# Expert loop: reassigning gate/up chunks to the two operand buffer pairs and merging the tensor engine's completion signals

A Trainium2 kernel in raw Bass, reviewed for correctness before it was run.

## The reference

~~~python
import jax, jax.numpy as jnp
from jax import lax
import numpy as np
D_MODEL = 1024
BATCH = 1
SEQ = 512
DEPTH = 2
DEC_BATCH = 8
DEC_SEQ = 8
PAST_LEN = 4096
PAGE_SIZE = 128
N_META = 16
N_MIXERS = 2
SC_WIDTH = 3
CF_WIDTH = 31
D_SC = D_MODEL
D_CF = D_MODEL
N_GROUPS = 4
EXPERTS_PER_GROUP = 8
N_EXPERTS = N_GROUPS * EXPERTS_PER_GROUP
TOP_K = 2
D_EXPERT = D_MODEL // 4
ALPHA = float((2 * DEPTH) ** 0.25)
BETA = float((8 * DEPTH) ** -0.25)
N_A = (DEPTH + 1) // 2
N_B = DEPTH // 2
LN_EPS = 1e-5
kernel_name = "hybrid_shortconv_conformer_hmoe_step"
def layer_norm(x, g, b):
    xf = x.astype(jnp.float32)
    mu = xf.mean(-1, keepdims=True)
    var = jnp.square(xf - mu).mean(-1, keepdims=True)
    y = (xf - mu) * lax.rsqrt(var + LN_EPS)
    return (y * g.astype(jnp.float32) + b.astype(jnp.float32)).astype(x.dtype)
def causal_dwconv(full, w):
    return lax.conv_general_dilated(
        full, w[:, None, :].astype(full.dtype), window_strides=(1,), padding="VALID",
        dimension_numbers=("NWC", "WIO", "NWC"), feature_group_count=full.shape[-1])
def short_conv_mixer(h, hist, w_in, conv_w, w_out):
    bcv = jnp.einsum("btd,de->bte", h, w_in)
    b_gate, c_gate, v = jnp.split(bcv, 3, axis=-1)
    full = jnp.concatenate([hist.astype(h.dtype), c_gate * v], axis=1)
    conv = causal_dwconv(full, conv_w)
    y = jnp.einsum("btc,cd->btd", b_gate * conv, w_out)
    return y, full[:, -(SC_WIDTH - 1):]
def conformer_conv_mixer(h, hist, w1, b1, conv_w, conv_b, ln_g, ln_b, w2, b2):
    ag = jnp.einsum("btd,de->bte", h, w1) + b1
    a, g = jnp.split(ag, 2, axis=-1)
    full = jnp.concatenate([hist.astype(h.dtype), a * jax.nn.sigmoid(g)], axis=1)
    c = causal_dwconv(full, conv_w) + conv_b
    c = jax.nn.silu(layer_norm(c, ln_g, ln_b))
    y = jnp.einsum("btc,cd->btd", c, w2) + b2
    return y, full[:, -(CF_WIDTH - 1):]
def hierarchical_moe(h, rg_w, rg_b, re_w, re_b, w_gate, w_up, w_down):
    bsz, t, d = h.shape
    x = h.reshape(-1, d)
    glog = (x @ rg_w + rg_b).astype(jnp.float32)
    gprob = jax.nn.softmax(glog, axis=-1)
    gp, gidx = lax.top_k(gprob, 1)
    elog = (x @ re_w + re_b).astype(jnp.float32).reshape(-1, N_GROUPS, EXPERTS_PER_GROUP)
    sel = jnp.take_along_axis(elog, gidx[:, :, None], axis=1)[:, 0]
    eprob = jax.nn.softmax(sel, axis=-1)
    ew, eidx = lax.top_k(eprob, TOP_K)
    ew = ew / ew.sum(-1, keepdims=True)
    in_group = jnp.einsum("nk,nke->ne", ew, jax.nn.one_hot(eidx, EXPERTS_PER_GROUP, dtype=jnp.float32))
    grp = gp * jax.nn.one_hot(gidx[:, 0], N_GROUPS, dtype=jnp.float32)
    gate = (grp[:, :, None] * in_group[:, None, :]).reshape(-1, N_EXPERTS).astype(h.dtype)
    hid = jax.nn.silu(jnp.einsum("nd,edf->nef", x, w_gate)) * jnp.einsum("nd,edf->nef", x, w_up)
    out = jnp.einsum("nef,efd->nd", hid * gate[:, :, None], w_down)
    return out.reshape(bsz, t, d)
def run_trunk(h, st_a, st_b, sc_w_in, sc_conv_w, sc_w_out, cf_w_pw1, cf_b_pw1, cf_conv_w,
              cf_conv_b, cf_ln_g, cf_ln_b, cf_w_pw2, cf_b_pw2, ln1_g, ln1_b, ln2_g, ln2_b,
              rt_group_w, rt_group_b, rt_expert_w, rt_expert_b, moe_w_gate, moe_w_up, moe_w_down):
    new_a, new_b = [], []
    ia, ib = 0, 0
    for i in range(DEPTH):
        if i % N_MIXERS == 0:
            m, s = short_conv_mixer(h, st_a[ia], sc_w_in[ia], sc_conv_w[ia], sc_w_out[ia])
            new_a.append(s)
            ia += 1
        else:
            m, s = conformer_conv_mixer(h, st_b[ib], cf_w_pw1[ib], cf_b_pw1[ib], cf_conv_w[ib],
                                        cf_conv_b[ib], cf_ln_g[ib], cf_ln_b[ib], cf_w_pw2[ib], cf_b_pw2[ib])
            new_b.append(s)
            ib += 1
        h = layer_norm(ALPHA * h + m, ln1_g[i], ln1_b[i])
        f = hierarchical_moe(h, rt_group_w[i], rt_group_b[i], rt_expert_w[i], rt_expert_b[i],
                             moe_w_gate[i], moe_w_up[i], moe_w_down[i])
        h = layer_norm(ALPHA * h + f, ln2_g[i], ln2_b[i])
    return h, jnp.stack(new_a), jnp.stack(new_b)
def setup_inputs(seed: int = 0) -> dict:
    key = jax.random.key(seed)
    ks = jax.random.split(key, 32)
    f32 = jnp.float32
    nrm = lambda k, shape, s: jax.random.normal(k, shape, f32) * s
    d, F = D_MODEL, D_EXPERT
    return {
        "x_prompt": nrm(ks[0], (BATCH, SEQ, d), 1.0),
        "x_sample": nrm(ks[1], (DEC_BATCH, DEC_SEQ, d), 1.0),
        "state_conv_a": nrm(ks[2], (N_A, DEC_BATCH, SC_WIDTH - 1, D_SC), 1.0),
        "state_conv_b": nrm(ks[3], (N_B, DEC_BATCH, CF_WIDTH - 1, D_CF), 1.0),
        "meta_tokens": nrm(ks[4], (N_META, d), 1.0),
        "sc_w_in": nrm(ks[5], (N_A, d, 3 * D_SC), d ** -0.5),
        "sc_conv_w": nrm(ks[6], (N_A, SC_WIDTH, D_SC), SC_WIDTH ** -0.5),
        "sc_w_out": nrm(ks[7], (N_A, D_SC, d), BETA * D_SC ** -0.5),
        "cf_w_pw1": nrm(ks[8], (N_B, d, 2 * D_CF), d ** -0.5),
        "cf_b_pw1": nrm(ks[9], (N_B, 2 * D_CF), 0.02),
        "cf_conv_w": nrm(ks[10], (N_B, CF_WIDTH, D_CF), CF_WIDTH ** -0.5),
        "cf_conv_b": nrm(ks[11], (N_B, D_CF), 0.02),
        "cf_ln_g": 1.0 + nrm(ks[12], (N_B, D_CF), 0.02),
        "cf_ln_b": nrm(ks[13], (N_B, D_CF), 0.02),
        "cf_w_pw2": nrm(ks[14], (N_B, D_CF, d), BETA * D_CF ** -0.5),
        "cf_b_pw2": nrm(ks[15], (N_B, d), 0.02),
        "ln1_g": 1.0 + nrm(ks[16], (DEPTH, d), 0.02),
        "ln1_b": nrm(ks[17], (DEPTH, d), 0.02),
        "ln2_g": 1.0 + nrm(ks[18], (DEPTH, d), 0.02),
        "ln2_b": nrm(ks[19], (DEPTH, d), 0.02),
        "rt_group_w": nrm(ks[20], (DEPTH, d, N_GROUPS), d ** -0.5),
        "rt_group_b": nrm(ks[21], (DEPTH, N_GROUPS), 0.01),
        "rt_expert_w": nrm(ks[22], (DEPTH, d, N_EXPERTS), d ** -0.5),
        "rt_expert_b": nrm(ks[23], (DEPTH, N_EXPERTS), 0.01),
        "moe_w_gate": nrm(ks[24], (DEPTH, N_EXPERTS, d, F), d ** -0.5),
        "moe_w_up": nrm(ks[25], (DEPTH, N_EXPERTS, d, F), d ** -0.5),
        "moe_w_down": nrm(ks[26], (DEPTH, N_EXPERTS, F, d), BETA * F ** -0.5),
    }
def reference(x_prompt, x_sample, state_conv_a, state_conv_b, meta_tokens, sc_w_in, sc_conv_w,
              sc_w_out, cf_w_pw1, cf_b_pw1, cf_conv_w, cf_conv_b, cf_ln_g, cf_ln_b, cf_w_pw2,
              cf_b_pw2, ln1_g, ln1_b, ln2_g, ln2_b, rt_group_w, rt_group_b, rt_expert_w,
              rt_expert_b, moe_w_gate, moe_w_up, moe_w_down):
    weights = (sc_w_in, sc_conv_w, sc_w_out, cf_w_pw1, cf_b_pw1, cf_conv_w, cf_conv_b, cf_ln_g,
               cf_ln_b, cf_w_pw2, cf_b_pw2, ln1_g, ln1_b, ln2_g, ln2_b, rt_group_w, rt_group_b,
               rt_expert_w, rt_expert_b, moe_w_gate, moe_w_up, moe_w_down)
    bsz = x_prompt.shape[0]
    meta = jnp.broadcast_to(meta_tokens.astype(x_prompt.dtype)[None], (bsz, N_META, D_MODEL))
    hp = jnp.concatenate([meta, x_prompt], axis=1)
    zero_a = jnp.zeros((N_A, bsz, SC_WIDTH - 1, D_SC), x_prompt.dtype)
    zero_b = jnp.zeros((N_B, bsz, CF_WIDTH - 1, D_CF), x_prompt.dtype)
    hp, new_a_p, new_b_p = run_trunk(hp, zero_a, zero_b, *weights)
    y_prompt = hp[:, N_META:]
    hs, new_a_s, new_b_s = run_trunk(x_sample, state_conv_a, state_conv_b, *weights)
    return (y_prompt, hs, new_a_p, new_b_p, new_a_s, new_b_s)
_drawn_inputs = setup_inputs
def setup_inputs(seed=0):
    import zlib
    import numpy as np
    out = dict(_drawn_inputs(seed))
    spreads = {}
    factors = {'cf_conv_b': 5.497,
     'cf_ln_g': 17.641,
     'cf_ln_b': 37.373,
     'cf_b_pw2': 16.217,
     'rt_group_b': 114.414,
     'rt_expert_b': 6.693}
    for name, (base, spread) in spreads.items():
        noise = np.random.default_rng([zlib.crc32(name.encode()), seed]).standard_normal(out[name].shape)
        drawn = base * np.exp(spread * noise) if base else spread * noise
        out[name] = __import__('jax').numpy.asarray(drawn.astype(out[name].dtype))
    for name, factor in factors.items():
        out[name] = (out[name] * factor).astype(out[name].dtype)
    return out
~~~

## The kernel before

This version passed the check below.

Parts that the change does not touch are left out, as marked.

~~~python
from contextlib import ExitStack
import concourse.bass as bass
from concourse import mybir
ALU = mybir.AluOpType
ACT = mybir.ActivationFunctionType
F32 = mybir.dt.float32
F32R = mybir.dt.float32r
I32 = mybir.dt.int32
U32 = mybir.dt.uint32
BF16 = mybir.dt.bfloat16
AX = mybir.AxisListType.X
P = 128
BANK = 512
ALPHA = 4.0 ** 0.25
LN_EPS = 1e-5
def build_decoder_step(nc, x_prompt, x_sample, state_a, state_b, meta, sc_w_in, sc_conv_w, sc_w_out,
                       cf_w1, cf_b1, cf_conv_w, cf_conv_b, cf_ln_g, cf_ln_b, cf_w2, cf_b2,
                       ln1_g, ln1_b, ln2_g, ln2_b, rg_w, rg_b, re_w, re_b, w_gate, w_up, w_down,
                       y_prompt, y_sample, new_a_prompt, new_b_prompt, new_a_sample, new_b_sample):
    _, SEQ, D = x_prompt.shape
    NS, DS, _ = x_sample.shape
    META = meta.shape[0]
    DEPTH, E, _, F = w_gate.shape
    G = rg_w.shape[2]
    EG = E // G
    KA, KB = sc_conv_w.shape[1], cf_conv_w.shape[1]
    HA, HB = KA - 1, KB - 1
    NP = META + SEQ
    T = NP + NS * DS
    NT = -(-T // P)
    ROWS = [min(P, T - t * P) for t in range(NT)]
    C = D // P
    HALF = T // 2
    PH = NP - HALF
    assert NP > HALF and NP - (NT - 1) * P == META and T % 2 == 0 and HALF <= BANK
    WA = HA + NP
    LA = WA + NS * (HA + DS)
    WB = HB + NP
    LB = WB + NS * (HB + DS)
    SA = HA + NS * HA
    SB = HB + NS * DS
    PAIRS = 2 * T
    XROWS = PAIRS + P
    TILES = (PAIRS - E) // P + E
    TAB = 48
    assert TILES + 4 <= TAB <= P and PAIRS > 2 * P
    T_EXPERT, T_RAW, T_UPTO, T_LAST = (i * TAB for i in range(4, 8))
    PIECES = ((0, P // 4), (P // 4, P // 2), (P // 2, P))
    MOVED = 16 * len(PIECES)
    COLS = 5
    EARLY = 2
    SLOT = 3 * C * F
    SLOTS = 4
    SHARED = SLOTS - 1
    assert E % SLOTS == 0
    WIN_BLOCKS = 2
    PW_BLOCKS = 3
    DH = D // 2
    with ExitStack() as ctx:
        def sb(name, shape, dt=F32):
            return ctx.enter_context(nc.sbuf_tensor(name, shape, dt))
        def sem(name):
            return ctx.enter_context(nc.semaphore(name))
        ps = ctx.enter_context(nc.psum_tensor("ps", [P, 8, BANK], F32))
        B_TURN, B_RANK, B_LOGIT = 6, 4, 5
        B_GU, B_HIDT, B_Y = 0, 1, 2
        DIAGS = 8
# ... lines 68 to 78 left out
        KC = C // 2
# ... lines 80 to 85 left out
        NV = KA * C + 2 * C + 3 * C
# ... lines 87 to 122 left out
        PE_CONVS = (1, 4)
        DVE_CONVS = [j for j in range(C) if j not in PE_CONVS]
        glu_of = {j: glu[i % 2] for i, j in enumerate(DVE_CONVS)} | {j: glu[2 + i] for i, j in enumerate(PE_CONVS)}
        CUT = 20
        PLAN_B = [("P", 0), ("P", 1), ("P", 2), ("P", 3), ("C", 1, 0, CUT), ("P", 4), ("P", 5), ("C", 1, CUT, KB),
                  ("P", 6), ("P", 7), ("C", 4, 0, KB)]
        assert C == 8
        NHB = NS * HB // 2
# ... lines 131 to 134 left out
        FK = F // P
# ... lines 136 to 145 left out
        NB = len(picked)
# ... lines 147 to 150 left out
        KBR = KB * C // 2
        cfrows = [work[0:KBR, P * (1 + i):P * (2 + i)] for i in range(2)]
        harows = work[0:NS * HA, 3 * P:3 * P + D]
        xs = [nc.dram_tensor(f"x_sorted{l}", (XROWS, D), F32).ap() for l in range(DEPTH)]
        ys = [nc.dram_tensor(f"y_sorted{l}", (XROWS, D), F32).ap() for l in range(DEPTH)]
# ... lines 156 to 197 left out
        h_mul = sem("h_mul")
        var_ready, sd_ready, rstd_ready = sem("var_ready"), sem("sd_ready"), sem("rstd_ready")
        ln_gained, ln_done = sem("ln_gained"), sem("ln_done")
        logits_done, logits_read = sem("logits_done"), sem("logits_read")
        exp_in, exp_out = sem("exp_in"), sem("exp_out")
        cols_ready, cols_turned = sem("cols_ready"), sem("cols_turned")
        picks_ready, ranked, pos_ready, tab_ready = sem("picks_ready"), sem("ranked"), sem("pos_ready"), sem("tab_ready")
        step_s = sem("dve_step")
        pool_step = sem("pool_step")
        scattered = sem("scattered")
        L = range(DEPTH)
        x_loaded = [sem(f"x_loaded{l}") for l in L]
        x_turned = [sem(f"x_turned{l}") for l in L]
        xT_act = [sem(f"xT_act{l}") for l in L]
        xT_dve = [sem(f"xT_dve{l}") for l in L]
        gu_done = [sem(f"gu_done{l}") for l in L]
        silu_done = [sem(f"silu_done{l}") for l in L]
        hid_done = [sem(f"hid_done{l}") for l in L]
        hid_turned = [sem(f"hid_turned{l}") for l in L]
        hidT_act = [sem(f"hidT_act{l}") for l in L]
        hidT_ready = [sem(f"hidT_ready{l}") for l in L]
        a_hi_ready, a_lo_ready, a_used = [[sem(f"{n}{l}") for l in L] for n in ("a_hi_ready", "a_lo_ready", "a_used")]
        b_own_hi, b_waits = [[sem(f"{n}{l}") for l in L] for n in ("b_own_hi", "b_waits")]
        b_hi_ready, b_lo_ready, b_used = [[sem(f"{n}{l}") for l in L] for n in ("b_hi_ready", "b_lo_ready", "b_used")]
        y_done = [sem(f"y_done{l}") for l in L]
        y_act = [sem(f"y_act{l}") for l in L]
        y_dve = [sem(f"y_dve{l}") for l in L]
        y_stored = [sem(f"y_stored{l}") for l in L]
        ys_complete = sem("ys_complete")
        gathered = [sem(f"gathered{b}") for b in range(NB)]
        combined = sem("combined")
        out_stored = sem("out_stored")
        NWIN, NWOUT = C // WIN_BLOCKS, 2
        NPW, NPW2 = -(-C // PW_BLOCKS), 2
        MIX_SLOTS = [NWIN + NWOUT, NPW + NPW2]
        SEQ_MIX = [0, MIX_SLOTS[0] + E]
        SEQ_EXP = [MIX_SLOTS[0], MIX_SLOTS[0] + E + MIX_SLOTS[1]]
        MIX_PLACES = [(0, 1, 2, 0, 1, 2), (0, 1, 0, 2, 1)]
        assert [len(v) for v in MIX_PLACES] == MIX_SLOTS
        def place(n):
            layer = 0 if n < SEQ_MIX[1] else 1
            if n >= SEQ_EXP[layer]:
                return (n - SEQ_EXP[layer]) % SLOTS
            return MIX_PLACES[layer][n - SEQ_MIX[layer]]
        def prior(n):
            return max((m for m in range(n) if place(m) == place(n)), default=None)
        class Product:
            def __init__(self, index, n, col, pitch, frees):
                self.index, self.n, self.col, self.pitch, self.frees = index, n, col, pitch, frees
        def products(layer):
            out = []
            for j in range(C):
                per = WIN_BLOCKS if layer == 0 else PW_BLOCKS
                nb = min(per, C - j // per * per)
                groups = 3 if layer == 0 else 2
                for r in range(groups):
                    out.append(Product(groups * j + r, SEQ_MIX[layer] + j // per, (r * nb + j % per) * P,
                                       groups * nb * P, r == groups - 1 and j % per == nb - 1))
            return out
        PRODUCTS = [products(0), products(1)]
        SPLITS = [0, 2 * len(PRODUCTS[0])]
# ... lines 259 to 261 left out
        LAG = 2
# ... lines 263 to 265 left out
        ring_chunks = ring[:, 0:SLOTS * SLOT].rearrange("p (s u q n) -> p s u q n", s=SLOTS, u=3, n=2 * F)
        def gu_chunk(rank, c):
            return ring_gu[:, bass.ds(rank % SLOTS, 1), 0:2, c, :, :]
        def down_chunk(rank, k):
            return ring_chunks[:, bass.ds(rank % SLOTS, 1), 2, 2 * k:2 * k + 2, :]
        def as_gu(ap):
            return ap.rearrange("p (o k u f) -> p o u k f", o=1, u=2, k=2)
        def as_down(ap):
# ... lines 274 to 285 left out
        def _(sp):
# ... lines 287 to 291 left out
            def mixer_pieces(layer, i):
# ... lines 293 to 308 left out
                return [(v, w2[0].rearrange("(j p) n -> p j n", p=P)[:, :, half * DH:(half + 1) * DH])]
            def load_expert(layer, r, number=None):
                s = ring[:, r % SLOTS * SLOT:(r % SLOTS + 1) * SLOT]
                u = C * F
# ... lines 313 to 326 left out
            for layer in L:
                if layer > 0:
                    sp.wait_ge(tab_ready, layer)
                for i in range(MIX_SLOTS[layer] + SLOTS):
# ... lines 331 to 337 left out
                    if m is not None and place(n) != SHARED:
                        if layer > 0 and m < SEQ_MIX[layer]:
                            at = T_UPTO + m - SEQ_EXP[layer - 1]
                            upto = sp.value_load(tab[0:1, at:at + 1], min_val=0, max_val=TILES)
                            sp.wait_ge(y_done[layer - 1], upto + 1)
                        else:
                            used = sum(MIX_SLOTS[:layer]) + m - SEQ_MIX[layer] + 1
                            sp.wait_ge(mixer_slots_used, used)
                    if n == 1:
                        for t in range(NT):
                            sp.wait_ge(h_loaded[t], 16 if 0 < t < NT - 1 else 32)
                        sp.wait_ge(rows_loaded, 16 * 8)
                    if i < MIX_SLOTS[layer]:
# ... lines 351 to 356 left out
                with sp.Fori(1, E // SLOTS) as g:
                    for r in range(SLOTS):
# ... lines 359 to 362 left out
                        upto = sp.value_load(tab[0:1, bass.ds(g * SLOTS + (T_UPTO + r - SLOTS), 1)],
                                             min_val=0, max_val=TILES)
                        sp.wait_ge(y_done[layer], upto + 1)
                        load_expert(layer, r, g * SLOTS + r)
                for r in range(SLOTS):
# ... lines 368 to 370 left out
            for t in range(NT):
# ... lines 372 to 374 left out
                r0 = t * P + lo - META
                sp.dma_start(y_prompt[0, r0:r0 + hi - lo, :], h[lo:hi, t, :]).then_inc(out_stored, 16)
                if t == NT - 1:
                    sp.dma_start(y_sample.rearrange("s t d -> (s t) d"), h[META:ROWS[t], t, :]).then_inc(out_stored, 16)
            sp.wait_ge(out_stored, 16 * (NT + 1))
        @block.scalar
        def _(act):
# ... lines 382 to 426 left out
            def split_hi(layer, p):
                act.wait_ge(weights_ready, p.n + 1)
                for c in range(2):
                    i = SPLITS[layer] + 2 * p.index + c
                    if i >= 2:
                        act.wait_ge(w_used, i - 1)
                    nc.scalar.copy(w_hi[:, i % 2], raw_chunk(p, c)).then_inc(w_hi_ready, 1)
            def scale_h(t, signal):
                nc.scalar.mul(h[0:ROWS[t], t, :], h[0:ROWS[t], t, :], ALPHA).then_inc(signal, 1)
# ... lines 436 to 439 left out
            def state_rows(layer, n):
                act.wait_ge(state_turned, layer + 1)
                if layer == 0:
                    act.wait_ge(pads_stored, 32)
                else:
                    act.wait_ge(hist_turned, 2)
                for i in range(2):
                    last = nc.scalar.copy(stage[0:n, i * DH:(i + 1) * DH], ps[0:n, 4 + i, :])
                last.then_inc(state_act, 1)
                act.wait_ge(state_act, layer + 1)
            def experts(l):
                act.wait_ge(tab_ready, l + 1)
                last, before_last = last_tile(act), tile_before_last(act)
                def move(place, signal, pieces):
                    for i, (dst, src) in enumerate(pieces):
                        act.dma_start(dst, src, **(dict(cond=place % 4 > i - 1) if i else {})).then_inc(signal, 16)
                def load_x(place):
                    row = place // 4
                    move(place, x_loaded[l], [(x_rows[a:b], xs[l][bass.ds(row + a, b - a), :]) for a, b in PIECES])
                def copy_xT(s):
                    act.wait_ge(x_turned[l], s + 1)
                    nc.scalar.copy(xT_hi.rearrange("p (b k) n -> p b (k n)", b=2),
                                   ps[:, B_TURN:B_TURN + 2, :]).then_inc(xT_act[l], 1)
                def hi(buffer, chunk):
                    view = as_gu if len(chunk.shape) == 5 else as_down
                    nc.scalar.copy(view(buffer), chunk).then_inc(a_hi_ready[l], 1)
                def copy_y(s, first):
                    act.wait_ge(y_done[l], s + 2)
                    if not first:
                        act.wait_ge(y_stored[l], MOVED * s)
                    nc.scalar.copy(y_rows[:, 0:DH], ps[:, B_Y, :]).then_inc(y_act[l], 1)
                def store_y(done, place):
                    row = place // 4
                    act.wait_ge(y_act[l], done)
                    act.wait_ge(y_dve[l], done)
                    move(place, y_stored[l], [(ys[l][bass.ds(row + a, b - a), :], y_rows[a:b]) for a, b in PIECES])
                def body(s, before, first=False, ends=False):
                    rank, rank_before, place_y, place_x = record(mybir.EngineType.Activation, s)
                    if before is not None:
                        for k in range(FK):
                            act.wait_ge(a_used[l], 4 * before + (k + 3))
                            hi(a_hi[:, k], down_chunk(rank_before, k))
                    act.wait_ge(gu_done[l], s + 1)
                    if before is not None:
                        act.wait_ge(hid_done[l], s)
                    nc.scalar.activation(silu_sb, ps[:, B_GU, 0:F], ACT.Silu).then_inc(silu_done[l], 1)
                    copy_xT(s + 1)
                    if not ends:
                        act.wait_ge(weights_ready, rank + (SEQ_EXP[l] + 1))
                        act.wait_ge(b_used[l], 2 * s + 2)
                        nc.scalar.copy(as_gu(b_hi[:, 1]), gu_chunk(rank, 1)).then_inc(b_hi_ready[l], 1)
                    load_x(place_x)
                    if before is not None and not first:
                        store_y(before, place_y)
                    if not ends:
                        for i in range(2):
                            act.wait_ge(a_used[l], 4 * s + (i + 1))
                            hi(a_hi[:, i], gu_chunk(rank, 2 + i))
                    if before is not None:
                        copy_y(before, first)
                    act.wait_ge(hid_turned[l], s + 1)
                    nc.scalar.copy(hidT_hi, ps[:, B_HIDT, 0:F].rearrange("p (k n) -> p k n", k=FK)).then_inc(hidT_act[l], 1)
                act.wait_ge(scattered, 16 * 2 * NT * (l + 1))
                act.wait_ge(pads_stored, 32)
                rank, *_, place_x = record(mybir.EngineType.Activation, -1)
                load_x(act.value_load(tab[0:1, 3:4], min_val=0, max_val=4 * PAIRS + 3))
                act.wait_ge(weights_ready, rank + (SEQ_EXP[l] + 1))
                nc.scalar.copy(as_gu(b_hi[:, 1]), gu_chunk(rank, 1)).then_inc(b_hi_ready[l], 1)
                for i in range(2):
                    hi(a_hi[:, i], gu_chunk(rank, 2 + i))
                copy_xT(0)
                load_x(place_x)
                for t in range(2):
                    scale_h(t, h_scaled)
                body(0, None)
                body(1, 0, first=True)
                with act.Fori(2, last) as s:
                    body(s, s - 1)
                body(last, before_last, ends=True)
                _, rank, place, _ = record(mybir.EngineType.Activation, last + 1)
                place_last = record(mybir.EngineType.Activation, last + 2)[2]
                store_y(last, place)
                for k in range(FK):
                    act.wait_ge(a_used[l], 4 * last + (k + 1))
                    hi(a_hi[:, k], down_chunk(rank, k))
                copy_y(last, False)
                store_y(last + 1, place_last)
                for t in range(2, NT):
                    scale_h(t, h_scaled)
                act.wait_ge(x_loaded[l], (last + 3) * MOVED)
                act.wait_ge(y_stored[l], (last + 1) * MOVED)
                act.sem_inc(ys_complete, 1)
            for t in range(NT):
                copy_hT(t)
            act.wait_ge(rows_turned, 1)
            nc.scalar.copy(cvec[:], ps[:, 0, 0:NV + KB * C])
            nc.scalar.copy(hist_a[:].rearrange("p c n -> p (c n)"), ps[:, 1, 0:C * NS * HA]).then_inc(rows_act, 1)
            for t in range(NT):
                scale_h(t, h_scaled)
            for p in PRODUCTS[0]:
# ... lines 540 to 546 left out
                pair = 2 * ((3 * j) % 4)
                nc.scalar.copy(c_sb[j % 2].rearrange("p (a n) -> p a n", a=2),
                               ps[:, pair:pair + 2, 0:HALF]).then_inc(c_copied, 1)
            state_rows(0, SA)
# ... lines 551 to 642 left out
        def _(pool):
            done = [0]
            def step(ins):
                done[0] += 1
                ins.then_inc(pool_step, 1)
                pool.wait_ge(pool_step, done[0])
            step(nc.gpsimd.memset(ident[:], 0.0))
# ... lines 650 to 657 left out
            for dst, base, down in ((iota_m[:], -64, 0), (iota_p[:, 0:1], 0, 1), (iota_p[:, 1:2], 0, P)):
                step(nc.gpsimd.iota(dst.bitcast(I32), pattern=[[1, dst.shape[1]]], base=base, channel_multiplier=down))
                nc.gpsimd.tensor_copy(dst, dst.bitcast(I32)).then_inc(iota_made, 1)
            def split_lo(layer, p):
                for c in range(2):
# ... lines 663 to 669 left out
            for layer in L:
                if layer == 1:
                    pool.wait_ge(b2_loaded, 16)
                    for t in range(NT):
                        n = ROWS[t]
                        pool.wait_ge(h_mul, t + 1)
                        nc.gpsimd.tensor_tensor(h[0:n, t, :], h[0:n, t, :], stage[0:n, :], ALU.add).then_inc(h_scaled, 1)
                if layer == 0:
                    for p in PRODUCTS[0]:
                        split_lo(0, p)
                else:
                    made = 0
                    for what in PLAN_B:
# ... lines 683 to 686 left out
                        for k in range(what[2], what[3]):
                            if made >= DIAGS:
                                pool.wait_ge(diag_used, made - DIAGS + 1)
                            nc.gpsimd.tensor_scalar(diag[:, made % DIAGS, :], ident[:], cf_tap(k, what[1]), None,
                                                    ALU.mult).then_inc(diag_ready, 1)
                            made += 1
                pool.wait_ge(pos_ready, layer + 1)
                for t in range(NT):
                    n = ROWS[t]
                    for c in range(2):
                        i = c * NT + t
                        pool.indirect_dma_start(xs[layer][0:PAIRS, :],
                                                bass.IndirectOffsetOnAxis(ap=posi[0:n, i:i + 1], axis=0),
                                                h[0:n, t, :], None).then_inc(scattered, 16)
                pool.wait_ge(tab_ready, layer + 1)
                last = last_tile(pool)
                def seen(semaphore, value):
                    pool.wait_ge(semaphore, value)
                    pool.sem_inc(b_waits[layer], 1)
                def split_pair(s, first):
                    rank = rank_of(pool, s)
                    seen(weights_ready, rank + (SEQ_EXP[layer] + 1))
                    if not first:
                        seen(b_used[layer], 2 * s - 1)
                    nc.gpsimd.tensor_copy(as_gu(b_hi[:, 0]), gu_chunk(rank, 0)).then_inc(b_own_hi[layer], 1)
                    for i, ready in enumerate((b_own_hi, b_hi_ready)):
                        seen(ready[layer], s + 1)
                        nc.gpsimd.tensor_tensor(as_gu(b_lo[:, i]), gu_chunk(rank, i), as_gu(b_hi[:, i]).bitcast(F32),
                                                ALU.subtract).then_inc(b_lo_ready[layer], 1)
                split_pair(0, True)
                with pool.Fori(1, last + 1) as s:
                    split_pair(s, False)
                pool.wait_ge(ys_complete, layer + 1)
                for t in range(NT):
                    n = ROWS[t]
                    if t >= NB:
                        pool.wait_ge(combined, layer * NT + t - NB + 1)
                    for c in range(2):
                        i = c * NT + t
                        pool.indirect_dma_start(picked[t % NB][0:n, c, :], None, ys[layer][0:PAIRS, :],
                                                bass.IndirectOffsetOnAxis(ap=posi[0:n, i:i + 1], axis=0),
                                                ).then_inc(gathered[t % NB], 16)
        @block.tensor
        def _(pe):
# ... lines 731 to 741 left out
            def product_T(layer, p, pair, done):
                for c in range(2):
# ... lines 744 to 746 left out
                    for kc in range(KC):
                        k = c * KC + kc
                        for w, x in ((w_hi, hT_hi), (w_hi, hT_lo), (w_lo, hT_hi)):
                            for a in range(2):
                                last = nc.tensor.matmul(ps[:, pair + a, 0:HALF], w[:, i % 2, kc, :],
                                                        x[:, k, a * HALF:(a + 1) * HALF],
                                                        start=(k == 0 and w is w_hi and x is hT_hi),
                                                        stop=(k == C - 1 and w is w_lo))
                    if c == 0:
                        last.then_inc(w_used, 1)
# ... lines 757 to 781 left out
            def mixer_tail(layer):
# ... lines 783 to 793 left out
                route(layer, NT - 1)
            def rank(layer):
                pe.wait_ge(picks_ready, layer + 1)
                for t in range(NT):
                    for u in range(t + 1):
                        nc.tensor.matmul(ps[:, B_RANK, t * E:(t + 1) * E], ones16[:] if u < t else before16[:],
                                         pick16[:, u, :], start=(u == 0), stop=(u == t))
                for u in range(NT):
# ... lines 802 to 809 left out
            def experts(l):
                pe.wait_ge(tab_ready, l + 1)
                last = last_tile(pe)
                def turn_x(s):
                    pe.wait_ge(x_loaded[l], (s + 1) * MOVED)
                    xv = x_rows.rearrange("p (q k) -> p k q", k=C)
                    for k in range(C):
                        last = nc.tensor.transpose(ps[:, B_TURN + k // 4, (k % 4) * P:(k % 4 + 1) * P],
                                                   xv[:, k, :], ident[:])
                        if k == 0 and isinstance(s, int) and s == 0:
                            last.then_inc(y_done[l], 1)
                    last.then_inc(x_turned[l], 1)
                def in_parts(out, x, w, first, last, columns):
                    (x_hi, x_lo), (hi, lo) = x, w
                    for i, (xp, wp) in enumerate(((x_hi, hi), (x_hi, lo), (x_lo, hi))):
                        ins = nc.tensor.matmul(out, xp, columns(wp), start=(first and i == 0), stop=(last and i == 2))
                    return ins
                def gate_up(s, peeled):
                    pe.wait_ge(xT_act[l], s + 1)
                    pe.wait_ge(xT_dve[l], s + 1)
                    if not (peeled and s == 0):
                        pe.wait_ge(hid_done[l], s)
                    for c in range(C // 2):
                        if c < 2:
                            pe.wait_ge(b_lo_ready[l], 2 * s + (c + 1))
                            w, used = (b_hi[:, c], b_lo[:, c]), b_used[l]
                        else:
                            pe.wait_ge(a_lo_ready[l], c - 1 if peeled and s == 0 else 4 * s + (c - 3))
                            w, used = (a_hi[:, c - 2], a_lo[:, c - 2]), a_used[l]
                        for i in range(2):
                            k = 2 * c + i
                            ins = in_parts(ps[:, B_GU, :], (xT_hi[:, k, :], xT_lo[:, k, :]), w, k == 0, k == C - 1,
                                           lambda v: v[:, i * 2 * F:(i + 1) * 2 * F])
                        ins.then_inc(used, 1)
                    pe.wait_ge(a_used[l], 2 if peeled and s == 0 else 4 * s)
                    pe.sem_inc(gu_done[l], 1)
                def down(s, number, first):
                    pe.wait_ge(hidT_ready[l], s + 1)
                    if not first:
                        pe.wait_ge(y_act[l], s)
                        pe.wait_ge(y_dve[l], s)
                    for k in range(FK):
                        pe.wait_ge(a_lo_ready[l], number + (k + 1))
                        for half in range(2):
                            ins = in_parts(ps[:, B_Y + half, :], (hidT_hi[:, k, :], hidT_lo[:, k, :]),
                                           (a_hi[:, k], a_lo[:, k]), k == 0, k == FK - 1,
                                           lambda v: v[:, half * DH:(half + 1) * DH])
                        ins.then_inc(a_used[l], 1)
                    pe.wait_ge(a_used[l], number + 2)
                    pe.sem_inc(y_done[l], 1)
                def turn_hid(s):
                    pe.wait_ge(hid_done[l], s + 1)
                    hv = hid.rearrange("p (q k) -> p k q", k=FK)
                    for k in range(FK):
                        last = nc.tensor.transpose(ps[:, B_HIDT, k * P:(k + 1) * P], hv[:, k, :], ident[:])
                    last.then_inc(hid_turned[l], 1)
                def body(s, peeled):
                    gate_up(s, peeled)
                    turn_x(s + 1)
                    if not (peeled and s == 0):
                        down(s - 1, 4 * s, peeled)
                    turn_hid(s)
                pe.wait_ge(z_done, 2 * NT * (l + 1))
                turn_x(0)
                body(0, True)
# ... lines 875 to 878 left out
            for t in range(NT):
                pe.wait_ge(h_loaded[t], 16 if 0 < t < NT - 1 else 32)
                turn_h(t)
            pe.wait_ge(rows_loaded, 16 * 8)
# ... lines 883 to 892 left out
            for p in PRODUCTS[0]:
                j, r = p.index // 3, p.index % 3
                if p.index >= 4:
                    pe.wait_ge((a_mixed, c_copied, cv_done)[r], j - 1 if r == 0 else j)
                product_T(0, p, 2 * (p.index % 4), q_done)
            pe.wait_ge(kept, C)
# ... lines 899 to 913 left out
            def turn_history(i):
# ... lines 915 to 920 left out
                last.then_inc(hist_turned, 1)
            def conv_taps(i, j, k0, k1, used):
                if k0 == 0:
                    pe.wait_ge(glu_done, j + 1)
# ... lines 925 to 929 left out
                for k in range(k0, k1):
                    pe.wait_ge(diag_ready, used + 1)
                    d = diag[:, used % DIAGS, :]
                    ends = dict(start=(k == 0), stop=(k == KB - 1))
# ... lines 934 to 940 left out
                if k1 == KB:
                    pe.wait_ge(diag_used, used)
                    pe.sem_inc(pe_conv_done, 1)
                return used
            used = convs = 0
            for what in PLAN_B:
# ... lines 947 to 951 left out
                for r in range(2):
                    p = PRODUCTS[1][2 * j + r]
                    if p.index >= 3:
                        pe.wait_ge((glu_done, sig_done)[r], j - 1 if r == 0 else j)
                    product_T(1, p, 2 * (p.index % 3), g_done)
                    if j == 0:
# ... lines 958 to 987 left out
        def _(dve):
            done = [0]
            def step(ins):
                done[0] += 1
                ins.then_inc(step_s, 1)
                dve.wait_ge(step_s, done[0])
            nc.vector.memset(ones[:], 1.0)
# ... lines 995 to 1057 left out
            def route(layer):
# ... lines 1059 to 1104 left out
                H = E // 2
# ... lines 1106 to 1154 left out
                for i in range(2):
                    nc.vector.tensor_scalar(tab[:, T_LAST + i:T_LAST + i + 1], incl[0:1, 1, E - 1:E], float(i + 1), None,
                                            ALU.subtract)
                dve.wait_ge(cols_turned, layer + 1)
# ... lines 1159 to 1165 left out
            def experts(l):
                dve.wait_ge(tab_ready, l + 1)
                last, before_last = last_tile(dve), tile_before_last(dve)
                def copy_xT(s):
                    dve.wait_ge(xT_act[l], s + 1)
                    nc.vector.tensor_tensor(xT_lo.rearrange("p (b k) n -> p b (k n)", b=2), ps[:, B_TURN:B_TURN + 2, :],
                                            xT_hi.rearrange("p (b k) n -> p b (k n)", b=2).bitcast(F32),
                                            ALU.subtract).then_inc(xT_dve[l], 1)
                def lo(i, number, chunk):
                    dve.wait_ge(a_hi_ready[l], number + 1)
                    view = as_gu if len(chunk.shape) == 5 else as_down
                    nc.vector.tensor_tensor(view(a_lo[:, i]), chunk, view(a_hi[:, i]).bitcast(F32),
                                            ALU.subtract).then_inc(a_lo_ready[l], 1)
                def copy_y(s, first):
                    dve.wait_ge(y_done[l], s + 2)
                    if not first:
                        dve.wait_ge(y_stored[l], MOVED * s)
                    nc.vector.tensor_copy(y_rows[:, DH:D], ps[:, B_Y + 1, :]).then_inc(y_dve[l], 1)
                def body(s, before, first=False, ends=False):
                    rank, rank_before = record(mybir.EngineType.DVE, s, 2)
                    if before is not None:
                        for k in range(FK):
                            lo(k, 4 * s + k, down_chunk(rank_before, k))
                    dve.wait_ge(silu_done[l], s + 1)
                    if before is not None:
                        dve.wait_ge(hid_turned[l], s)
                    nc.vector.tensor_tensor(hid, silu_sb, ps[:, B_GU, F:2 * F], ALU.mult).then_inc(hid_done[l], 1)
                    copy_xT(s + 1)
                    if not ends:
                        for c in range(2):
                            lo(c, 4 * s + (2 + c), gu_chunk(rank, 2 + c))
                    if before is not None:
                        copy_y(before, first)
                    dve.wait_ge(hidT_act[l], s + 1)
                    nc.vector.tensor_tensor(hidT_lo, ps[:, B_HIDT, 0:F].rearrange("p (k n) -> p k n", k=FK),
                                            hidT_hi.bitcast(F32), ALU.subtract).then_inc(hidT_ready[l], 1)
                rank = rank_of(dve, 0)
                for c in range(2):
                    lo(c, c, gu_chunk(rank, 2 + c))
                copy_xT(0)
                body(0, None)
                body(1, 0, first=True)
                with dve.Fori(2, last) as s:
                    body(s, s - 1)
                body(last, before_last, ends=True)
                rank = rank_of(dve, last)
                for k in range(FK):
                    lo(k, 4 * last + (2 + k), down_chunk(rank, k))
                copy_y(last, False)
            def combine(layer):
                for t in range(NT):
                    n, b = ROWS[t], t % NB
                    uses = sum(1 for u in range(NT) if u % NB == b) * layer + t // NB + 1
                    dve.wait_ge(gathered[b], 32 * uses)
# ... lines 1220 to 1228 left out
                    ln_apply(m)
                    if layer == 0 and t >= 1:
                        copy_hT(2 * NT + t - 1)
                if layer == 0:
# ... lines 1233 to 1238 left out
            for j in range(C):
# ... lines 1240 to 1246 left out
                ins = nc.vector.tensor_tensor(seqs(u[:, WA:LA], HA + DS)[:, :, HA:HA + DS],
                                              seqs(ps[:, pair + 1, PH:HALF], DS), seqs(c[:, NP:T], DS), ALU.mult)
                ins.then_inc(cv_done, 1)
                dve.wait_ge(cv_done, j + 1)
                nc.vector.tensor_copy(keep[:, j, 0:HA], u[:, NP:WA])
# ... lines 1252 to 1264 left out
                ins = nc.vector.tensor_tensor(seqs(m[:, NP:T], DS), seqs(ps[:, pair + 1, PH:HALF], DS),
                                              seqs(sampled, HA + DS)[:, :, 0:DS], ALU.mult)
                ins.then_inc(a_mixed, 1)
            mixer_tail(0)
            route(0)
# ... lines 1270 to 1272 left out
            for i in range(4):
                ins = nc.vector.memset(glu[i][:, 0:HB], 0.0)
            ins.then_inc(zeros_made, 1)
            taken = 0
            def gate(j):
# ... lines 1278 to 1280 left out
                for out, in0, in1 in (
# ... lines 1282 to 1285 left out
                    ins = nc.vector.scalar_tensor_tensor(out=out, in0=in0, scalar=bias_a(j), in1=in1,
                                                         op0=ALU.add, op1=ALU.mult)
                ins.then_inc(glu_done, 1)
                dve.wait_ge(glu_done, j + 1)
                dve.wait_ge(hist_read, 2)
# ... lines 1291 to 1296 left out
            for j in range(C):
# ... lines 1298 to 1301 left out
                for k in range(KB):
                    for out, src in ((m[:, 0:NP], u[:, k:k + NP]),
# ... lines 1304 to 1306 left out
                        else:
                            dve.wait_ge(conv_step, taken - 1)
                            ins = nc.vector.scalar_tensor_tensor(out=out, in0=src, scalar=cf_tap(k, j), in1=out,
                                                                 op0=ALU.mult, op1=ALU.add)
                        ins.then_inc(conv_step, 1)
                        taken += 1
                dve.wait_ge(conv_step, taken)
# ... lines 1314 to 1316 left out
            ins = nc.vector.tensor_scalar(mean_sb.rearrange("p (a n) -> p a n", a=2), ps[:, 6:8, 0:HALF], 1.0 / D, None,
                                          ALU.mult)
            ins.then_inc(mean_ready, 1)
            dve.wait_ge(mean_ready, 1)
            for j in range(C):
# ... lines 1322 to 1331 left out
_INS = ['x_prompt', 'x_sample', 'state_conv_a', 'state_conv_b', 'meta_tokens', 'sc_w_in', 'sc_conv_w', 'sc_w_out',
# ... lines 1333 to 1335 left out
def kernel(**inputs):
# ... lines 1337 to 1342 left out
    for name in _INS:
        a = _np.ascontiguousarray(inputs[name])
        arrays[f"in_{name}_dram"] = a
        args.append(nc.dram_tensor(f"in_{name}_dram", a.shape, _mybir.dt.from_np(a.dtype), kind="ExternalInput").ap())
# ... lines 1347 to 1349 left out
    for i, shape in enumerate(outs):
        args.append(nc.dram_tensor(f"out_{i}_dram", shape, _mybir.dt.float32, kind="ExternalOutput").ap())
# ... lines 1352 to 1355 left out
~~~

## The change

The expert loop splits each weight chunk into high and low parts held in two buffer pairs, one split by Pool and ScalarE, the other by ScalarE and VectorE. The change gives gate/up chunks 0 and 3 to the `b` pair and chunks 1 and 2 to the `a` pair, so the `a` buffers come free before the gate/up product ends and the down-projection splits can start sooner. With the last chunk on `b_used`, that semaphore also announces the finished gate/up product, so `gu_done` goes. The last down matmul now raises `y_done` itself, so the tensor engine no longer waits on its own semaphore twice per tile.

~~~diff
--- before.py
+++ after.py
@@ -209,9 +209,8 @@
         x_loaded = [sem(f"x_loaded{l}") for l in L]
         x_turned = [sem(f"x_turned{l}") for l in L]
         xT_act = [sem(f"xT_act{l}") for l in L]
         xT_dve = [sem(f"xT_dve{l}") for l in L]
-        gu_done = [sem(f"gu_done{l}") for l in L]
         silu_done = [sem(f"silu_done{l}") for l in L]
         hid_done = [sem(f"hid_done{l}") for l in L]
         hid_turned = [sem(f"hid_turned{l}") for l in L]
         hidT_act = [sem(f"hidT_act{l}") for l in L]
@@ -476,26 +475,28 @@
                 def body(s, before, first=False, ends=False):
                     rank, rank_before, place_y, place_x = record(mybir.EngineType.Activation, s)
                     if before is not None:
                         for k in range(FK):
-                            act.wait_ge(a_used[l], 4 * before + (k + 3))
+                            act.wait_ge(a_used[l], 3 * s + k)
                             hi(a_hi[:, k], down_chunk(rank_before, k))
-                    act.wait_ge(gu_done[l], s + 1)
+                    act.wait_ge(b_used[l], 2 * s + 2)
                     if before is not None:
                         act.wait_ge(hid_done[l], s)
                     nc.scalar.activation(silu_sb, ps[:, B_GU, 0:F], ACT.Silu).then_inc(silu_done[l], 1)
                     copy_xT(s + 1)
                     if not ends:
                         act.wait_ge(weights_ready, rank + (SEQ_EXP[l] + 1))
-                        act.wait_ge(b_used[l], 2 * s + 2)
-                        nc.scalar.copy(as_gu(b_hi[:, 1]), gu_chunk(rank, 1)).then_inc(b_hi_ready[l], 1)
+                        nc.scalar.copy(as_gu(b_hi[:, 1]), gu_chunk(rank, 3)).then_inc(b_hi_ready[l], 1)
                     load_x(place_x)
                     if before is not None and not first:
                         store_y(before, place_y)
                     if not ends:
                         for i in range(2):
-                            act.wait_ge(a_used[l], 4 * s + (i + 1))
-                            hi(a_hi[:, i], gu_chunk(rank, 2 + i))
+                            if before is not None and i == 1:
+                                act.wait_ge(y_done[l], s + 1)
+                            else:
+                                act.wait_ge(a_used[l], i + 1 if before is None else 3 * s + 2)
+                            hi(a_hi[:, i], gu_chunk(rank, 1 + i))
                     if before is not None:
                         copy_y(before, first)
                     act.wait_ge(hid_turned[l], s + 1)
                     nc.scalar.copy(hidT_hi, ps[:, B_HIDT, 0:F].rearrange("p (k n) -> p k n", k=FK)).then_inc(hidT_act[l], 1)
@@ -503,11 +504,11 @@
                 act.wait_ge(pads_stored, 32)
                 rank, *_, place_x = record(mybir.EngineType.Activation, -1)
                 load_x(act.value_load(tab[0:1, 3:4], min_val=0, max_val=4 * PAIRS + 3))
                 act.wait_ge(weights_ready, rank + (SEQ_EXP[l] + 1))
-                nc.scalar.copy(as_gu(b_hi[:, 1]), gu_chunk(rank, 1)).then_inc(b_hi_ready[l], 1)
+                nc.scalar.copy(as_gu(b_hi[:, 1]), gu_chunk(rank, 3)).then_inc(b_hi_ready[l], 1)
                 for i in range(2):
-                    hi(a_hi[:, i], gu_chunk(rank, 2 + i))
+                    hi(a_hi[:, i], gu_chunk(rank, 1 + i))
                 copy_xT(0)
                 load_x(place_x)
                 for t in range(2):
                     scale_h(t, h_scaled)
@@ -519,9 +520,12 @@
                 _, rank, place, _ = record(mybir.EngineType.Activation, last + 1)
                 place_last = record(mybir.EngineType.Activation, last + 2)[2]
                 store_y(last, place)
                 for k in range(FK):
-                    act.wait_ge(a_used[l], 4 * last + (k + 1))
+                    if k == 0:
+                        act.wait_ge(a_used[l], 3 * last + 2)
+                    else:
+                        act.wait_ge(y_done[l], last + 1)
                     hi(a_hi[:, k], down_chunk(rank, k))
                 copy_y(last, False)
                 store_y(last + 1, place_last)
                 for t in range(2, NT):
@@ -710,9 +714,9 @@
                         seen(b_used[layer], 2 * s - 1)
                     nc.gpsimd.tensor_copy(as_gu(b_hi[:, 0]), gu_chunk(rank, 0)).then_inc(b_own_hi[layer], 1)
                     for i, ready in enumerate((b_own_hi, b_hi_ready)):
                         seen(ready[layer], s + 1)
-                        nc.gpsimd.tensor_tensor(as_gu(b_lo[:, i]), gu_chunk(rank, i), as_gu(b_hi[:, i]).bitcast(F32),
+                        nc.gpsimd.tensor_tensor(as_gu(b_lo[:, i]), gu_chunk(rank, 3 * i), as_gu(b_hi[:, i]).bitcast(F32),
                                                 ALU.subtract).then_inc(b_lo_ready[layer], 1)
                 split_pair(0, True)
                 with pool.Fori(1, last + 1) as s:
                     split_pair(s, False)
@@ -829,21 +833,21 @@
                     pe.wait_ge(xT_dve[l], s + 1)
                     if not (peeled and s == 0):
                         pe.wait_ge(hid_done[l], s)
                     for c in range(C // 2):
-                        if c < 2:
-                            pe.wait_ge(b_lo_ready[l], 2 * s + (c + 1))
-                            w, used = (b_hi[:, c], b_lo[:, c]), b_used[l]
+                        if c in (0, 3):
+                            b = c // 3
+                            pe.wait_ge(b_lo_ready[l], 2 * s + (b + 1))
+                            w, used = (b_hi[:, b], b_lo[:, b]), b_used[l]
                         else:
-                            pe.wait_ge(a_lo_ready[l], c - 1 if peeled and s == 0 else 4 * s + (c - 3))
-                            w, used = (a_hi[:, c - 2], a_lo[:, c - 2]), a_used[l]
+                            a = c - 1
+                            pe.wait_ge(a_lo_ready[l], a + 1 if peeled and s == 0 else 4 * s + (a - 1))
+                            w, used = (a_hi[:, a], a_lo[:, a]), a_used[l]
                         for i in range(2):
                             k = 2 * c + i
                             ins = in_parts(ps[:, B_GU, :], (xT_hi[:, k, :], xT_lo[:, k, :]), w, k == 0, k == C - 1,
                                            lambda v: v[:, i * 2 * F:(i + 1) * 2 * F])
                         ins.then_inc(used, 1)
-                    pe.wait_ge(a_used[l], 2 if peeled and s == 0 else 4 * s)
-                    pe.sem_inc(gu_done[l], 1)
                 def down(s, number, first):
                     pe.wait_ge(hidT_ready[l], s + 1)
                     if not first:
                         pe.wait_ge(y_act[l], s)
@@ -853,11 +857,9 @@
                         for half in range(2):
                             ins = in_parts(ps[:, B_Y + half, :], (hidT_hi[:, k, :], hidT_lo[:, k, :]),
                                            (a_hi[:, k], a_lo[:, k]), k == 0, k == FK - 1,
                                            lambda v: v[:, half * DH:(half + 1) * DH])
-                        ins.then_inc(a_used[l], 1)
-                    pe.wait_ge(a_used[l], number + 2)
-                    pe.sem_inc(y_done[l], 1)
+                        ins.then_inc(a_used[l] if k == 0 else y_done[l], 1)
                 def turn_hid(s):
                     pe.wait_ge(hid_done[l], s + 1)
                     hv = hid.rearrange("p (q k) -> p k q", k=FK)
                     for k in range(FK):
@@ -1192,17 +1194,17 @@
                     nc.vector.tensor_tensor(hid, silu_sb, ps[:, B_GU, F:2 * F], ALU.mult).then_inc(hid_done[l], 1)
                     copy_xT(s + 1)
                     if not ends:
                         for c in range(2):
-                            lo(c, 4 * s + (2 + c), gu_chunk(rank, 2 + c))
+                            lo(c, 4 * s + (2 + c), gu_chunk(rank, 1 + c))
                     if before is not None:
                         copy_y(before, first)
                     dve.wait_ge(hidT_act[l], s + 1)
                     nc.vector.tensor_tensor(hidT_lo, ps[:, B_HIDT, 0:F].rearrange("p (k n) -> p k n", k=FK),
                                             hidT_hi.bitcast(F32), ALU.subtract).then_inc(hidT_ready[l], 1)
                 rank = rank_of(dve, 0)
                 for c in range(2):
-                    lo(c, c, gu_chunk(rank, 2 + c))
+                    lo(c, c, gu_chunk(rank, 1 + c))
                 copy_xT(0)
                 body(0, None)
                 body(1, 0, first=True)
                 with dve.Fori(2, last) as s:
~~~

## The check

The check is the build for the chip, then a run in the instruction-level simulator with its race detector on. The run must end, and the outputs must be finite and agree with the reference within bounds. The ways it can end:

A. it passes
B. a data race: two accesses to the same memory (SBUF, PSUM or DRAM) that nothing orders, a PSUM bank conflict among them
C. a semaphore race: a wait that different increments can meet, or an increment or clear that is not ordered with a wait and can change what the wait sees
D. deadlock or hang: instructions wait on each other for ever, whether the build finds the cycle, the simulator stops, or the run times out
E. NaN or inf turns up in an output or on the way
F. wrong values: finite, but they differ from the reference by more than the check allows
G. a read of memory that was never written or still holds another tile's data, or an access out of bounds
H. the build refuses the kernel: no space, an operand or instruction that the hardware rules do not allow, or a check of the builder such as low-precision accumulation
I. the chip stops the program with an error

## The review, before the run

The riskiest part is the renumbering of `a_used`, which falls from four increments per tile to three.

**`a_used`, by PE.**
- `gate_up(0)` gives 1 and 2. `gate_up(1)` gives 3 and 4, and `down(0)` with k=0 gives 5.
- For s ≥ 1, chunk 1 of `gate_up(s)` brings it to 3s, chunk 2 to 3s+1, and `down(s-1)` k=0 to 3s+2.

**`y_done`, by PE.** The first transpose of `turn_x(0)` gives 1. `down(s-1)` k=1 then gives s+1.

**ScalarE waits on these.**
- The down splits wait for `3 * s + k`. k=0 needs chunk 1 consumed (3s) and k=1 needs chunk 2 (3s+1). Both match `a = c - 1`.
- The next gate/up split into `a_hi[:, 0]` waits for `3 * s + 2`, which is `down(s-1)` k=0. The split into `a_hi[:, 1]` waits for `y_done` at s+1, which is `down(s-1)` k=1.
- Body 0 has no down before it, and `before is None` selects 1 and 2. In body 1, `before` is 0, and the tests use `is not None`, so it takes the general branch: 5 and `y_done` 2. Both are right.
- The epilogue waits for `3 * last + 2` and `y_done` at `last + 1`. Both are reached by `down(last-1)`.
- `copy_y` waits for s+2, reached by `down(s)` k=1, as before.

**`a_lo`.** VectorE writes it only after `a_hi_ready`, so it inherits ScalarE's wait. PE waits for `4 * s + (a - 1)`, that is 4s−1 and 4s. VectorE's numbers are unchanged: 1 and 2 at the start, 3 and 4 in body 0, 5 to 8 in body 1. These agree.

**`b` pair.**
- Chunk 0 raises `b_used` to 2s+1 and chunk 3 to 2s+2. Pool reuses buffer 0 after `2 * s - 1`, which is chunk 0 of the previous tile.
- ScalarE's wait for `2 * s + 2` moved earlier but still precedes the copy into `b_hi[:, 1]`. Pool's write of `b_lo[:, 1]` follows `b_hi_ready`, so it follows that wait.

**PSUM bank `B_GU`.** ScalarE now reads after `b_used` reaches 2s+2, raised by the final matmul of chunk 3. The Trainium skill page "TensorE: Matmul & The Clock Gate" says matmuls start and end in program order, so chunks 0 to 2 are covered. The earlier version relied on the same order, since only the last matmul of each chunk signals. VectorE's read follows `silu_done`, and PE overwrites after `hid_done`.

**Effects of dropping PE's own waits.**
- `xT_hi` is rewritten after the `b_used` wait and `x_turned`.
- `hidT_hi` and `hidT_lo` are rewritten after `copy_y`, so after `y_done` for the tile that read them.
- The `B_Y` banks are still guarded by `y_act` and `y_dve`. `B_TURN` is guarded by `xT_act` and `xT_dve`, and `B_HIDT` by `hidT_ready`.

**Ring slots.** SP still waits for `upto + 1` on `y_done`. The k=1 matmul follows PE's waits on `a_lo_ready` and `b_lo_ready`, so every ring read by ScalarE, VectorE and Pool for that tile is behind it. An expert without tiles still has the first transpose's increment.

**Semaphore ownership.** `a_used`, `b_used` and `y_done` are raised by PE alone, in program order. `y_done` no longer mixes sequencer and engine increments.

**Deadlock.** Chunk 3 of tile s needs the `b_hi[:, 1]` copy made in ScalarE's body s−1. That copy waits only for chunk 3 of tile s−1. The `a` splits in body s−1 wait for `down(s-2)`, which PE runs before `gate_up(s)`. No cycle appears.

**Indices.** PE takes chunks 0 and 3 from `b` and 1 and 2 from `a`. ScalarE uses `gu_chunk(rank, 3)` and `1 + i`, VectorE `1 + c`, Pool `3 * i`, in prologue and body alike. The k order and the start/stop flags are unchanged, so the numerics are too.

**Build.** Both visible uses of `gu_done` are removed. Register products such as `3 * s` are no novelty, since `MOVED * s` multiplies by 48.

**Least trusted place.** The `a_hi[:, 1]` handover through `y_done` deserves the least trust, because one buffer is now freed by two semaphores in turn. The PE loop tail, left out of the listing, must still call `down(last, 4 * last + 2, ...)`, as VectorE's numbering implies.

A 89%, B 4%, C 2%, D 2%, E 0.5%, F 1%, G 0.5%, H 0.9%, I 0.1%

Forecast: A.

## The result

The version passed the check.

## Which parts matter

Each of these was run through the same check:

- the change without its part at lines 213 to 482 (from `gu_done = [sem(f"gu_done{l}") for l in L]`) of the kernel before: deadlocked ("DeadlockException: Deadlock detected! / simulate(): machine quiescent with 13 timeline(s) still parked — deadlock: /   core 0 I-10176: parked on SemWait { wait: SyncWait { sync_type: semaphore, id: 215, ant_name: Some("y_done0"), wait_mode: sem_ge_reg, wait_value: None, wait_reg: Some("SP_tmp_196") }, receive_overhead_ns: 0 }")
- the change without its part at lines 489 to 497 (from `act.wait_ge(b_used[l], 2 * s + 2)`) of the kernel before: deadlocked ("DeadlockException: Deadlock detected! / simulate(): machine quiescent with 29 timeline(s) still parked — deadlock: /   core 0 I-10200: parked on SemWait { wait: SyncWait { sync_type: semaphore, id: 213, ant_name: Some("y_done0"), wait_mode: sem_ge_reg, wait_value: None, wait_reg: Some("SP_tmp_328") }, receive_overhead_ns: 0 }")

## Why

The change holds because every wait on `a_used` moved from four increments a tile to three together with the tensor engine's increments. The readers of `gu_done` and of the second down increment moved to signals that the tensor engine still raises.

**`a_used` and `y_done`.** `gate_up(0)` brings `a_used` to 2. For s ≥ 1, chunk 1 of `gate_up(s)` brings it to 3s, chunk 2 to 3s+1, and `down(s-1)` with k=0 to 3s+2. The k=1 matmul raises `y_done` to s+1, by `ins.then_inc(a_used[l] if k == 0 else y_done[l], 1)`. ScalarE's `3 * s + k`, `3 * s + 2` and `y_done` at `s + 1` each name the last reader of the buffer being overwritten. VectorE writes `a_lo` behind `a_hi_ready`, so it inherits that order.

**Bank `B_GU` and `xT_hi`.** Chunk 3 now sits on the `b` pair, so `act.wait_ge(b_used[l], 2 * s + 2)` means the whole gate/up product is done. Chunks 0 to 2 are covered by the order of matmuls on the tensor engine. If chunk 3 had stayed on `a`, that wait would have released ScalarE before the sum was complete (not run).

**Run without lines 213 to 482.**
- ScalarE's body(0) stands at `act.wait_ge(gu_done[l], s + 1)`, waiting for 1. The tensor engine's body(0) finishes `gate_up(0)` and `turn_x(1)` and stands in `turn_hid(0)` at `hid_done` 1. VectorE stands in body(0) at `silu_done` 1.
- Nothing raises `gu_done` any more, so ScalarE never runs Silu. VectorE waits for ScalarE and the tensor engine for VectorE.
- `y_done` stays at 1, which leaves SP parked on `y_done0` as the message says.
- The old down wait `4 * before + (k + 3)` was kept too. At s=3 its k=0 would ask for 11, which only `down(2)` k=0 reaches, and that needs this very split. The run stops long before this.

**Run without lines 489 to 497.** ScalarE keeps `4 * s + (i + 1)`.
- At s=0 it asks for 1 and 2, both reached.
- At s=1 it asks for 5, which is `down(0)` k=0, and 6. With k=1 moved to `y_done`, 6 comes only from chunk 1 of `gate_up(2)`. That is reachable, because `a_hi[:, 0]` has already been filled.
- At s=2, i=0 it asks for 9. `gate_up(2)` and `down(1)` end at 8, so 9 needs chunk 1 of `gate_up(3)`.
- There the tensor engine waits for `a_lo_ready` 11, and VectorE in body(2) waits for `a_hi_ready` 11. ScalarE has made 2+2+4+2 = 10, and the eleventh copy stands just behind its wait. The cycle is closed.
- The trip s=2 exists if each tile holds at most P rows: 1184 pairs at 128 rows need at least ten tiles.

This run also left ScalarE's `body` copying chunks 1, 2 and 3 into `b_hi[:, 1]` and `a_hi` as before, while ScalarE's prologue and the other engines used the new assignment. The products this would give never reached a comparison.

**What the evidence does not settle.** Both messages print only SP's parked wait. The ScalarE positions are counted from the code, not read from the tool. The semaphore ids fit: `y_done0` is 215 in the first run and 213 in the second, and the first keeps two `gu_done` semaphores declared earlier. The parts on Pool, VectorE, the tensor engine and ScalarE's prologue and epilogue were not left out one at a time (not run). The runs do not show that each new wait is the tightest possible, nor whether the change saves time.

## On a chip

The pass leaves open whether chip timing keeps the order that a single increment on the last matmul now stands for. The Trainium skill's "TensorE: Matmul & The Clock Gate" states that matmuls start and complete in program order, which supports it. No chip run of this kernel is shown.

## The review in hindsight

The forecast was right. The deciding step was numbering `a_used` per tile: "chunk 1 of `gate_up(s)` brings it to 3s, chunk 2 to 3s+1, and `down(s-1)` k=0 to 3s+2", then setting every wait against those numbers, with body 0, body 1 and the epilogue taken apart. The same numbers explain the second deadlock: asking for 9 at s=2 fails because the count stops at 8. The note on `gu_done` found its wait and its increment both gone, and the first run shows what a wait left behind does.

There is one real flaw. The deadlock paragraph says of the `b_hi[:, 1]` copy: "That copy waits only for chunk 3 of tile s−1." In ScalarE's queue the copy also stands behind the down splits, `hid_done`, `copy_xT` and `weights_ready`. The paragraph dismissed a cycle without walking these. The `hid_done`, `copy_xT` and `weights_ready` waits are unchanged from the version that passed, and the down-split waits were counted elsewhere in the review. That alone does not exclude a cycle, but the run ended, so the conclusion stood.

## What to carry to other kernels

When the number of increments per trip changes, recount every wait on that semaphore with real values for the peeled trips and the first loop trips. A stale multiplier can be met for two trips and hang on the third, as `4 * s + (i + 1)` would here. When a semaphore is dropped, look for any wait still on it. The wait printed in a deadlock message may be far downstream: here both messages name SP on `y_done0`, while by count ScalarE's waits close the chain.
